# A change to a kernel

A Trainium2 kernel in Tile for eight cores. Each change is traced through the code before it is run; then its result is given, and at the end why.

## The inputs

From the reference program:

~~~python
D_MODEL = 1024
BATCH = 1
SEQ = 2048
DEPTH = 1
N_MIXERS = 4
EPS = 1e-6
CONV_WIDTH = 31
HGRN_EXPAND = 128
HGRN_HEADS = D_MODEL // HGRN_EXPAND
HGRN_CHUNK = 64
POOL_WINDOWS = (2, 4, 8, 16)
POOL_GROUPS = len(POOL_WINDOWS)
POOL_DIM = D_MODEL // POOL_GROUPS
SB_HEADS = 16
SB_HEAD_DIM = D_MODEL // SB_HEADS
SB_BLOCK = 128
MOE_GROUPS = 4
MOE_EXPERTS_PER_GROUP = 8
MOE_EXPERTS = MOE_GROUPS * MOE_EXPERTS_PER_GROUP
MOE_TOP_K = 2
MOE_HIDDEN = D_MODEL // 2
MOE_BLOCK = 128
kernel_name = "hybrid_interleaved_conv_hgrn2_pool_stickbreak_hmoe"
_drawn_inputs = setup_float32
def setup_float32(seed: int = 0) -> dict:
    key = jax.random.key(0)
    ks = iter(jax.random.split(key, 40))
    def nrm(shape, scale):
        return jax.random.normal(next(ks), shape, jnp.float32) * scale
    D = D_MODEL
    NA, NB, NC, ND = (_n_layers_of(m) for m in range(N_MIXERS))
    inv = D ** -0.5
    E, F = MOE_EXPERTS, MOE_HIDDEN
    return {
        "x": nrm((BATCH, SEQ, D), 1.0),
        "c": nrm((BATCH, D), 1.0),
        "ada_w": nrm((DEPTH, D, 6 * D), 0.5 * inv),
        "ada_b": nrm((DEPTH, 6 * D), 0.02),
        "norm_mix_g": 1.0 + nrm((DEPTH, D), 0.05),
        "norm_ffn_g": 1.0 + nrm((DEPTH, D), 0.05),
        "final_g": 1.0 + nrm((D,), 0.05),
        "conv_w_in": nrm((NA, D, 2 * D), inv),
        "conv_b_in": nrm((NA, 2 * D), 0.02),
        "conv_w_dw": nrm((NA, CONV_WIDTH, D), CONV_WIDTH ** -0.5),
        "conv_b_dw": nrm((NA, D), 0.02),
        "conv_ln_g": 1.0 + nrm((NA, D), 0.05),
        "conv_ln_b": nrm((NA, D), 0.02),
        "conv_w_out": nrm((NA, D, D), inv),
        "hgrn_w_in": nrm((NB, D, 4 * D), inv),
        "hgrn_lb_logits": nrm((DEPTH, D), 0.5),
        "hgrn_norm_g": 1.0 + nrm((NB, D), 0.05),
        "hgrn_w_out": nrm((NB, D, D), inv),
        "pool_w": nrm((NC, POOL_GROUPS, POOL_DIM, POOL_DIM), POOL_DIM ** -0.5),
        "pool_b": nrm((NC, D), 0.02),
        "pool_scale": 1.0 + nrm((NC, D), 0.1),
        "sb_w_qkv": nrm((ND, D, 3 * D), inv),
        "sb_w_out": nrm((ND, D, D), inv),
        "moe_w_rg": nrm((DEPTH, D, MOE_GROUPS), inv),
        "moe_b_rg": nrm((DEPTH, MOE_GROUPS), 0.01),
        "moe_w_re": nrm((DEPTH, D, E), inv),
        "moe_b_re": nrm((DEPTH, E), 0.01),
        "moe_w_gate": nrm((DEPTH, E, D, F), inv),
        "moe_w_up": nrm((DEPTH, E, D, F), inv),
        "moe_w_down": nrm((DEPTH, E, F, D), F ** -0.5),
    }
def setup_float32(seed=0):
    import zlib
    import numpy as np
    out = dict(_drawn_inputs(seed))
    spreads = {}
    factors = {'ada_b': 2.886,
     'norm_mix_g': 4.592,
     'norm_ffn_g': 3.051,
     'conv_b_in': 8.0,
     'conv_b_dw': 7.935,
     'conv_ln_g': 4.365,
     'conv_ln_b': 8.0,
     'moe_b_rg': 8.0,
     'moe_b_re': 8.0}
    for name, (base, spread) in spreads.items():
        noise = np.random.default_rng([zlib.crc32(name.encode()), seed]).standard_normal(out[name].shape)
        drawn = base * np.exp(spread * noise) if base else spread * noise
        out[name] = __import__('jax').numpy.asarray(drawn.astype(out[name].dtype))
    for name, factor in factors.items():
        out[name] = (out[name] * factor).astype(out[name].dtype)
    return out
def setup_inputs():
    return {k: jnp.asarray(v).astype(jnp.bfloat16) for k, v in setup_float32(0).items()}
~~~

## The kernel

This version passes the check below. Parts that the changes do not touch are left out, as marked.

~~~python
import numpy as np
from concourse import mybir
import concourse.bass as bass
from concourse.libnrt import PhysicalAddress, get_dma_mask_from_physical, logical_to_physical_core_id
BF = mybir.dt.bfloat16
F32 = mybir.dt.float32
F16 = mybir.dt.float16
I32 = mybir.dt.int32
U32 = mybir.dt.uint32
AX = ("core_a", "core_b", "hbm")
ALU = mybir.AluOpType
AF = mybir.ActivationFunctionType
GROUP = [list(range(8))]
EPS = 1e-6
NEG = -1e30
def input_shard_spec():
    return {"ada_w": (None, None, AX)}
def kernel(tc, ins, outs):
    nc = tc.nc
    out = outs[0]
    V, S, G, T = nc.vector, nc.scalar, nc.gpsimd, nc.tensor
    pid = nc.partition_id()
# ... lines 23 to 29 left out
    hbuf = nc.dram_tensor("hbuf", [2048, 1024], BF)
    ybuf = nc.dram_tensor("ybuf", [2048, 1024], BF)
    rbuf = nc.dram_tensor("rbuf", [2048, 1024], BF)
    ubuf = nc.dram_tensor("ubuf", [1024, 292], F16)
    keep = tc.sbuf_pool(name="keep", bufs=1)
    kp = keep.__enter__()
    def kt(shape, dt, name):
        return kp.tile(shape, dt, name=name)
# ... lines 38 to 56 left out
    V.memset(mhalf[:], -0.5)
    def rsqrt(ap):
        G.tensor_tensor(ap, ap, mhalf[:, 0:ap.shape[-1]], ALU.pow)
    W = []
# ... lines 61 to 70 left out
    VT = kt([128, 128], F32, "VT")
# ... lines 72 to 76 left out
    SL = [kt([128, 512], F16, f"sl{i}") for i in range(2)]
    ysb = [kt([128, 1024], BF, f"ysb{i}") for i in range(6)]
    zz = kt([128, 512], BF, "zz")
# ... lines 80 to 84 left out
    wob = r1p.tile([128, 8, 1024], BF, name="wob")
    wo = wob[:].bitcast(F16)
    yT = r1p.tile([128, 8, 256], F16, name="yT")
    r2 = tc.sbuf_pool(name="r2", bufs=1, side="right")
    r2p = r2.__enter__()
    win = r2p.tile([128, 8, 2048], BF, name="win")
    hT = r2p.tile([128, 8, 289], F16, name="hT")
    U = r2p.tile([128, 8, 292], F16, name="U")
    U4 = r2p.tile([128, 8, 4, 284], F16, name="U4")
    wdT = r2p.tile([128, 8, 32], BF, name="wdT")
    wS = r2p.tile([128, 4, 8, 8], BF, name="wS")
    i4 = r2p.tile([128, 32], BF, name="i4")
    g1h = r2p.tile([128, 1024], F16, name="g1h")
    D = r2p.tile([128, 8, 4, 8, 32], BF, name="D")
# ... lines 99 to 102 left out
    ada = cp.tile([128, 8, 768], BF, name="ada")
    vrow = cp.tile([128, 128], BF, name="vrow")
    xh = cp.tile([32, 1024], BF, name="xh")
    wdr = cp.tile([31, 1024], BF, name="wdr")
# ... lines 107 to 111 left out
    for n, cnt in vecs:
        off[n] = r0
        r0 += cnt
    def load_vec(n, q):
        ap = ins[n]
        src = ap[:] if len(ap.shape) == 1 else ap[0, :]
        cnt = dict(vecs)[n]
        q.dma_start(out=vrow[off[n]:off[n] + cnt, :], in_=src.rearrange("(k p) -> k p", p=128))
    crow = cp.tile([8, 128], BF, name="crow")
    hoff = ((pid + 7) % 8) * 256 + 224
    def load_ada(h):
        nc.sync.dma_start(out=ada[:, 4 * h:4 * h + 4, :],
                          in_=ins["ada_w"][0, 512 * h:512 * h + 512, :].rearrange("(k p) f -> p k f", p=128))
# ... lines 125 to 135 left out
    w_in = ins["conv_w_in"][0]
    def load_win(c):
        for half in range(2):
            c0 = half * 1024 + c * 256
            nc.sync.dma_start(out=win[:, :, c0:c0 + 256], in_=w_in[:, c0:c0 + 256].rearrange("(k p) f -> p k f", p=128))
    load_win(0)
    def load_w(g, n):
        src = ins[("moe_w_gate", "moe_w_up", "moe_w_down")[n]]
        nc.sync.dma_start(out=W[g][n][:], in_=src[0, bass.ds(pid + g * 8, 1), :, :].rearrange("a (k p) f -> p (a k) f", p=128))
    def rowcast(halves, items):
        for n, dst in items:
            for h in range(2):
                for kk in range(4):
                    k = 4 * h + kk
                    for x, src in enumerate((bhi, blo)):
                        T.matmul(halves[h][:, kk * 128:(kk + 1) * 128], src[:, n, k:k + 1].to_broadcast([128, 128]), id16[:],
                                 start=(x == 0), stop=(x == 1))
                S.activation(dst[:, h * 512:(h + 1) * 512], halves[h], AF.Copy)
    with tc.psum_pool(name="psA", bufs=1) as pp:
        pm = pp.tile([128, 2, 512], F32, name="pm")
        pcv = pp.tile([128, 256], BF, name="pcv")
        T.transpose(pcv[:, 128:136], crow[:], idb[0:8, 0:8])
        cT = cp.tile([128, 8], F32, name="cT")
        V.tensor_copy(cT[:], pcv[:, 128:136])
        sg = cp.tile([128, 8], F32, name="csg")
        S.activation(sg[:], cT[:], AF.Sigmoid)
        cs = cp.tile([128, 8], F32, name="cs")
        V.tensor_tensor(cs[:], cT[:], sg[:], ALU.mult)
        chl = cp.tile([128, 8, 2], F16, name="chl")
# ... lines 165 to 171 left out
        mymod = cp.tile([128, 6], F32, name="mymod")
        V.tensor_reduce(mymod[:], pm[:, :, 0:12].rearrange("p h (t n) -> p t h n", n=2), mybir.AxisListType.XY, ALU.add)
        amod = cp.tile([128, 8, 6], F32, name="amod")
# ... lines 175 to 179 left out
        nc.sync.dma_start(out=wr[:, :, 4:36], in_=ins["moe_w_re"][0].rearrange("(k p) f -> p k f", p=128))
        nc.sync.dma_start(out=br[:, 0:4], in_=ins["moe_b_rg"][:, :])
        nc.sync.dma_start(out=br[:, 4:36], in_=ins["moe_b_re"][:, :])
        pw = pp.tile([128, 8, 32], BF, name="pwd")
        for k in range(8):
# ... lines 185 to 187 left out
        ss = cp.tile([128, 3], F32, name="ss")
        V.memset(ss[:], 1.0)
        jk = cp.tile([128, 1024], BF, name="jkp")
# ... lines 191 to 193 left out
        rs = cp.tile([128, 3], F32, name="rs")
        V.tensor_scalar(rs[:], ss[:], 1.0 / 1024, EPS, ALU.mult, ALU.add)
        rsqrt(rs[:])
        xs = cp.tile([128, 3, 1024], F16, name="xs")
        V.tensor_scalar(xs[:, 0, :], xo[:, 0, :], rs[:, 0:1], None, ALU.mult)
        S.activation(xs[:, 1, :], xo[:, 1, :], AF.Copy, scale=rs[:, 1:2])
        V.tensor_scalar(xs[0:32, 2, :], xh[:], rs[0:32, 2:3], None, ALU.mult)
        for t_ in [zz] + SL + ysb:
            tc.keep_in_program_order(V.memset(t_[:], 0.0))
        px = [pp.tile([128, 2, 512], F16, name=f"px{kk}") for kk in range(4)]
        for k in range(8):
# ... lines 205 to 210 left out
        for n in range(8):
            T.matmul(pm[:, 0, :], id16[:], xs[:, n % 2, 0:512], start=True, stop=True)
        with tc.collective(replica_groups=GROUP, shared_outs=[amod[:]], sems=1) as cc:
            cc.remote_dma_broadcast_einops(amod[:], mymod[:], remote_sem=cc.sems[0], repeat="R p f -> S p R f")
            cc.wait_inc(cc.sems[0], 16, acquire=[amod[:]])
        V.tensor_tensor(modT[:], amod[:].rearrange("p r f -> p (r f)"), VT[:, off["ada_b"]:off["ada_b"] + 48], ALU.add)
        sh1, sc1, g1, sh2, sc2, g2 = [modT[:, 8 * s:8 * s + 8] for s in range(6)]
        A1 = cp.tile([128, 8], F32, name="A1")
# ... lines 219 to 226 left out
        fgc = VT[:, off["final_g"]:off["final_g"] + 8]
        for n, src in enumerate((g1, A2[:], sh2, g2, fgc)):
            V.tensor_copy(bcol[:, n, :], src)
        V.tensor_copy(bhi[:], bcol[:])
        V.tensor_tensor(blo[:], bcol[:], bhi[:], ALU.subtract)
# ... lines 232 to 239 left out
        for k in range(8):
            (V if k in (0, 1, 3) else G).tensor_tensor(
                D[:, k], i4[:, None, None, :].to_broadcast([128, 4, 8, 32]), wS[:, :, k, :, None].to_broadcast([128, 4, 8, 32]), ALU.mult)
    r3.__exit__(None, None, None)
    r4 = tc.sbuf_pool(name="r4", bufs=1, side="right")
    r4p = r4.__enter__()
    y16 = r4p.tile([128, 8, 256], F16, name="y16")
    ysq = r4p.tile([128, 8, 256], BF, name="ysq")
    rl = r4p.tile([128, 2, 2, 128], F16, name="rl")
    st = r4p.tile([128, 4, 2], F32, name="st")
    z16 = r4p.tile([128, 128], F16, name="z16")
    V.memset(z16[:], 0.0)
    wk = r4p
    bin_ = VT[:, off["conv_b_in"]:off["conv_b_in"] + 16]
    psC = tc.psum_pool(name="psC", bufs=1)
    ppc = psC.__enter__()
    Y = [ppc.tile([128, 2, 256], F32, name=f"Y{i}") for i in range(4)]
    wk2p = tc.sbuf_pool(name="wk2", bufs=2, side="right")
    wk2 = wk2p.__enter__()
    units = [Y[u % 4][:, u // 4, :] for u in range(8)]
    bdw, lng, lnb = [VT[:, off[n]:off[n] + 8] for n in ("conv_b_dw", "conv_ln_g", "conv_ln_b")]
    def conv(u):
        for m_ in range(8):
            for i in range(4):
                T.matmul(units[u][32 * i:32 * i + 32, :], D[:, u, i, m_, :], U4[:, u, i, 4 * m_:4 * m_ + 256],
                         start=(m_ == 0), stop=(m_ == 7), tile_position=(0, 32 * i))
        V.tensor_scalar(y16[:, u, :], units[u], bdw[:, u:u + 1], None, ALU.add)
        S.activation(ysq[:, u, :], units[u], AF.Square, bias=bdw[:, u:u + 1])
    with tc.psum_pool(name="psB", bufs=2) as pp:
        for ct in range(8):
            pa = pp.tile([128, 289], F32, name="pa")
            pg = pp.tile([128, 289], F32, name="pg")
            for ps, c0 in ((pg, 1024), (pa, 0)):
                for k in range(8):
                    T.matmul(ps[:], win[:, k, c0 + ct * 128:c0 + (ct + 1) * 128], hT[:, k, :], start=(k == 0), stop=(k == 7))
            bb = wk2.tile([128, 2], F32, name="bb")
            V.tensor_tensor(bb[:, 1:2], pg[:, 288:289], bin_[:, 8 + ct:9 + ct], ALU.add)
            sgt = wk2.tile([128, 288], F32, name="sgt")
            S.activation(sgt[:], pg[:, 0:288], AF.Sigmoid, bias=bb[:, 1:2])
            V.tensor_tensor(bb[:, 0:1], pa[:, 288:289], bin_[:, ct:ct + 1], ALU.add)
            V.scalar_tensor_tensor(U[:, ct, 0:288], pa[:, 0:288], bb[:, 0:1], sgt[:], ALU.add, ALU.mult)
            V.tensor_scalar(U[:, ct, 0:32], U[:, ct, 0:32], pidt[:, 1:2], None, ALU.mult)
            nc.sync.dma_start(out=ubuf[ct * 128:ct * 128 + 128, :], in_=U[:, ct, :])
            if ct in (1, 3, 5, 6, 7):
                c0 = ct - 1 if ct < 6 else ct
                for s_ in range(4):
                    q = G if ct < 6 else (nc.sync, nc.scalar)[s_ % 2]
                    q.dma_start(out=U4[32 * s_:32 * s_ + 32, c0:ct + 1, :, :].rearrange("c k i x -> c (k i) x"),
                                      in_=ubuf[c0 * 128:ct * 128 + 128, s_ + 2:s_ + 286].rearrange("(k c) x -> c k x", c=32))
            if ct == 1:
                rowcast([Y[n][:].rearrange("p a b -> p (a b)") for n in (2, 3)], ((0, g1h),))
            if 2 <= ct < 6:
                for k in (2 * ct - 4, 2 * ct - 3):
                    tc.keep_in_program_order(V.tensor_tensor(wo[:, k, :], wob[:, k, :], g1h[:], ALU.mult))
            if ct >= 3:
                conv(ct - 3)
    V.tensor_copy(W[0][0][0:1, 0, 0:8], U4[0:1, 7, 0, 0:8])
    for g in range(2):
        for n in range(3):
            load_w(g, n)
    with tc.psum_pool(name="psD", bufs=1) as pp:
        pst = pp.tile([128, 4], F32, name="pst")
        plt = pp.tile([128, 2, 2, 128], F32, name="pln")
        RC = [pp.tile([128, 512], F32, name=f"rc{i}") for i in range(2)]
        T.matmul(pst[:], z16[:], ones16[:, 0:4], start=True, stop=False)
        def stats(u):
            for t in range(2):
                for x, (src, one) in enumerate(((y16, ones16), (ysq, onesb))):
                    T.matmul(pst[:, 2 * x + t:2 * x + t + 1], src[:, u, t * 128:(t + 1) * 128], one[:, 0:1], start=False,
                             stop=(u == 7 and x == 1 and t == 1))
        for u in range(4):
            stats(u)
        conv(5)
        stats(4)
        rowcast([r_[:] for r_ in RC], ((1, A2b), (2, B2b)))
        tc.keep_in_program_order(V.tensor_copy(wr32[:], wr[:]))
        tc.keep_in_program_order(V.tensor_copy(br32[:], br[:]))
        tc.keep_in_program_order(V.tensor_tensor(wrA[:], wr32[:], A2[:, :, None].to_broadcast([128, 8, 36]), ALU.mult))
        T.matmul(RC[0][:, 0:36], ones32[0:1, :], br32[:], start=True, stop=False)
        for k in range(8):
            T.matmul(RC[0][:, 0:36], bcol[:, 2, k:k + 1].to_broadcast([128, 128]), wr32[:, k, :], start=False, stop=(k == 7))
        tc.keep_in_program_order(V.tensor_copy(browb[:], RC[0][:, 0:36]))
        for u in range(6, 8):
            conv(u)
# ... lines 324 to 330 left out
        V.tensor_tensor(st[:, 2, :], st[:, 1, :], st[:, 2, :], ALU.subtract)
        V.tensor_scalar(st[:, 2, :], st[:, 2, :], 0.0, EPS, ALU.max, ALU.add)
        rsqrt(st[:, 2, :])
        V.scalar_tensor_tensor(st[:, 3, :], st[:, 0, :], -1.0, st[:, 2, :], ALU.mult, ALU.mult)
        for t in range(2):
            dl = wk2.tile([128, 2, 128], F32, name="dl")
# ... lines 337 to 342 left out
        for t in range(2):
            c = slice(128 * t, 128 * t + 128)
            zc = wk2.tile([128, 8, 128], F16, name="zc")
            tc.keep_in_program_order(V.tensor_tensor(zc[:], y16[:, :, c], rl[:, t, 0:1, :].to_broadcast([128, 8, 128]), ALU.mult))
            tc.keep_in_program_order(V.tensor_tensor(zc[:], zc[:], rl[:, t, 1:2, :].to_broadcast([128, 8, 128]), ALU.add))
            for u in range(8):
                S.activation(yT[:, u, c], zc[:, u, :], AF.Silu, scale=lng[:, u:u + 1], bias=lnb[:, u:u + 1])
# ... lines 350 to 352 left out
    r2.__exit__(None, None, None)
    late = tc.sbuf_pool(name="late", bufs=1, side="right")
    lp = late.__enter__()
    x2 = lp.tile([128, 2, 1024], F32, name="x2")
    hi = lp.tile([128, 2, 1024], BF, name="hi")
    for g in range(2, 4):
        W[g] = [lp.tile([128, 8, 512], BF, name=f"wg{g}"), lp.tile([128, 8, 512], BF, name=f"wu{g}"), lp.tile([128, 4, 1024], BF, name=f"wd{g}")]
    for n in range(3):
        load_w(2, n)
    wpool = tc.sbuf_pool(name="work", bufs=2, side="right")
    wk = wpool.__enter__()
    aroute = kt([128, 8, 2, 4], F32, "aroute")
    route = kt([128, 2, 4], F32, "route")
    wgt = kt([128, 2, 2], F32, "wgt")
    iota4 = kt([128, 8], F32, "iota4")
    G.iota(iota4[:], [[1, 8]], base=0, channel_multiplier=0, allow_small_or_imprecise_dtypes=True)
    junk2 = wk.tile([128, 1024], BF, name="junk2")
    gp = wk.tile([128, 2, 8], F32, name="gp")
    V.memset(gp[:], NEG)
    V.memset(route[:], 0.0)
    with tc.psum_pool(name="psE", bufs=1) as pp, \
            tc.collective(replica_groups=GROUP, shared_outs=[hbuf[:, :], aroute[:]], sems=2) as cc:
        po = [[pp.tile([128, 512], F32, name=f"po{i}{n}") for n in range(2)] for i in range(2)]
        s2s = [wk.tile([128, 1], F32, name="s2") for _ in range(2)]
        def normed(i):
            h2 = wk.tile([128, 1024], F32, name="h2")
            for n in range(2):
                c = slice(n * 512, (n + 1) * 512)
                tc.keep_in_program_order(V.scalar_tensor_tensor(h2[:, c], po[i][n][:], s2s[i][:], A2b[:, c], ALU.mult, ALU.mult))
                tc.keep_in_program_order(V.tensor_tensor(hi[:, i, c], h2[:, c], B2b[:, c], ALU.add))
            cc.remote_dma_broadcast_einops(hbuf[:, :].rearrange("(R i p) f -> i p R f", R=8, p=128)[i], hi[:, i, :],
                                           remote_sem=cc.sems[0], repeat="R p f -> S p R f")
        for i in range(2):
# ... lines 386 to 390 left out
        hlT = [wk.tile([128, 8, 128], F32, name="hlT") for _ in range(2)]
        plt = pp.tile([128, 2, 36], F32, name="pl")
        pl = [plt[:, i, :] for i in range(2)]
        for i in range(2):
            sq = wk.tile([128, 2], F32, name="sq")
# ... lines 396 to 403 left out
            for n in range(2):
                pt = pp.tile([128, 4, 128], F32, name=f"pt{(2 * i + n) % 3}")
# ... lines 406 to 415 left out
        L = wk.tile([128, 2, 36], F32, name="L")
# ... lines 417 to 419 left out
        gm = wk.tile([128, 2, 8], F32, name="gm")
        gi = wk.tile([128, 2, 8], U32, name="gi")
# ... lines 422 to 426 left out
        oh = wk.tile([128, 2, 4], F32, name="oh")
        V.tensor_tensor(oh[:], iota4[:, None, 0:4].to_broadcast([128, 2, 4]), route[:, :, 0:1].to_broadcast([128, 2, 4]), ALU.is_equal)
        ing4 = wk.tile([128, 2, 4, 8], F32, name="ing4")
        V.tensor_tensor(ing4[:], L[:, :, 4:36].rearrange("p i (g e) -> p i g e", g=4), oh[:, :, :, None].to_broadcast([128, 2, 4, 8]), ALU.mult)
        ing = wk.tile([128, 2, 8], F32, name="ing")
        V.tensor_reduce(ing[:], ing4[:].rearrange("p i g e -> p i e g"), mybir.AxisListType.X, ALU.add)
        v8 = wk.tile([128, 2, 8], F32, name="v8")
        i8 = wk.tile([128, 2, 8], U32, name="i8")
# ... lines 435 to 442 left out
        dd = wk.tile([128, 2, 6], F32, name="dd")
        tc.keep_in_program_order(V.tensor_tensor(dd[:, :, 0:4], gp[:, :, 0:4], gm[:, :, 0:1].to_broadcast([128, 2, 4]), ALU.subtract))
        V.tensor_tensor(dd[:, :, 4], v8[:, :, 0], v8[:, :, 1], ALU.subtract)
        V.tensor_tensor(dd[:, :, 5], v8[:, :, 1], v8[:, :, 0], ALU.subtract)
        sp = wk.tile([128, 2, 6], F32, name="sp")
        sn = wk.tile([128, 2, 4], F32, name="sn")
# ... lines 449 to 453 left out
        se = wk.tile([128, 2, 1], F32, name="se")
        V.tensor_reduce(se[:], sn[:], mybir.AxisListType.X, ALU.add)
        V.reciprocal(se[:], se[:])
        for i in range(2):
            V.tensor_scalar(wgt[:, i, :], sp[:, i, 4:6], se[:, i, :], 0.5, ALU.mult, ALU.mult)
        cc.wait_inc(cc.sems[1], 16, acquire=[aroute[:]])
        cc.wait_inc(cc.sems[0], 32, acquire=[hbuf[:, :]])
    wpool.__exit__(None, None, None)
    r1.__exit__(None, None, None)
    mpool = tc.sbuf_pool(name="moe", bufs=1)
    mp = mpool.__enter__()
    xg = mp.tile([128, 12, 1024], BF, name="xg")
    xsT = [mp.tile([128, 8, 512], BF, name=f"xsT{i}") for i in range(2)]
    hid = [mp.tile([128, 4, 512], BF, name=f"hid{i}") for i in range(2)]
    g2b, fgb = lp.tile([128, 1024], F32, name="g2b"), A2b
    psG = tc.psum_pool(name="psG", bufs=1)
    psg = psG.__enter__()
    PG = [psg.tile([128, 512], F32, name=f"pgt{i}") for i in range(2)]
    PU = [psg.tile([128, 512], F32, name=f"put{i}") for i in range(2)]
    PD = [psg.tile([128, 512], F32, name=f"pdt{i}") for i in range(2)]
    S.activation(hid[0][0:1, 0, 0:8], zz[0:1, 0:8], AF.Silu)
    io128 = kt([128, 128], F32, "io128")
    G.iota(io128[:], [[1, 128]], base=0, channel_multiplier=0, allow_small_or_imprecise_dtypes=True)
# ... lines 477 to 483 left out
    G.iota(cofs[:], [[0, 4], [128, 4]], base=0, channel_multiplier=0, allow_small_or_imprecise_dtypes=True)
    rt = aroute[:].rearrange("p r i f -> p (r i) f")
    m = kt([128, 17, 4], F16, "m")
    V.memset(m[:], 0.0)
    pos = kt([128, 16, 4], F32, "pos")
    tot = kt([1, 4], F32, "tot")
    cnt = kt([1, 4, 4], I32, "cnt")
    flag = kt([1, 2], I32, "flag")
    qofs = kt([128, 16], F32, "qofs")
    G.iota(qofs[:], [[128, 8], [0, 2]], base=1, channel_multiplier=0, allow_small_or_imprecise_dtypes=True)
    q1 = kt([128, 16], F32, "q1")
    mf = kt([128, 16, 4], F16, "mf")
    ri = kt([128, 2, 2], I32, "ri")
    gidx = kt([128, 16], I32, "gidx")
    sidx = kt([128, 16], I32, "sidx")
    ipool = tc.sbuf_pool(name="idx", bufs=1)
    ip = ipool.__enter__()
    it = {}
    def itile(shape, dt, name):
        if name not in it:
            it[name] = ip.tile(shape, dt, name=name)
        return it[name]
    def positions(ps):
        mine = itile([128, 16], F16, "mine")
        m2 = itile([128, 16], F16, "m2")
        V.tensor_scalar(mine[:], rt[:, :, 1], pidt[:, 0:1], None, ALU.is_equal)
        V.tensor_scalar(m2[:], rt[:, :, 2], pidt[:, 0:1], None, ALU.is_equal)
        V.tensor_tensor(mine[:], mine[:], m2[:], ALU.add)
        V.tensor_tensor(mf[:], iota4[:, None, 0:4].to_broadcast([128, 16, 4]), rt[:, :, 0:1].to_broadcast([128, 16, 4]), ALU.is_equal)
        V.tensor_tensor(m[:, 0:16, :], mf[:], mine[:, :, None].to_broadcast([128, 16, 4]), ALU.mult)
        pc = ps[:, 0:68].rearrange("p (j g) -> p j g", g=4)
        T.matmul(pc, tri16[:], m[:], start=True, stop=False)
        for j in range(16):
            T.matmul(pc[:, j + 1:17, :], ones16[:], m[:, j:j + 1, :].to_broadcast([128, 16 - j, 4]), start=False, stop=(j == 15))
        V.tensor_copy(pos[:], pc[:, 0:16, :])
        S.activation(tot[:], pc[0:1, 16, :], AF.Copy)
        pq = ps[:, 68:84]
        T.matmul(pq, tri16[:], mine[:], start=True, stop=False)
        T.matmul(pq[:, 1:16:2], ones16[:], mine[:, 0:16:2], start=False, stop=True)
    def sendrows(ps):
        pq = ps[:, 68:84]
        qs = itile([128, 16], F32, "qs")
        V.tensor_tensor(q1[:], pq, qofs[:], ALU.add)
        V.tensor_scalar(qs[:], pq, 128.0, 896.0, ALU.is_ge, ALU.mult)
        V.tensor_tensor(q1[:], q1[:], qs[:], ALU.add)
    def returns(ps):
        eq = itile([128, 2, 2, 8], F32, "eq")
        V.tensor_tensor(eq[:], iota4[:, None, None, :].to_broadcast([128, 2, 2, 8]), route[:, :, 1:3, None].to_broadcast([128, 2, 2, 8]),
                        ALU.is_equal)
        ind = itile([128, 2, 8], F16, "ind")
        V.tensor_tensor(ind[:], eq[:, :, 0, :], eq[:, :, 1, :], ALU.add)
        pr = ps[:, 84:100].rearrange("p (i c) -> p i c", i=2)
        T.matmul(pr, tri16[:], ind[:], start=True, stop=False)
        T.matmul(pr[:, 1, :], ones16[:], ind[:, 0, :], start=False, stop=True)
        V.tensor_tensor(eq[:], eq[:], pr[:, :, None, :].to_broadcast([128, 2, 2, 8]), ALU.mult)
        rp = itile([128, 2, 2], F32, "rp")
        V.tensor_reduce(rp[:], eq[:], mybir.AxisListType.X, ALU.add)
        rq = itile([128, 2, 2], F32, "rq")
        V.tensor_scalar(rq[:], rp[:], 128.0, 896.0, ALU.is_ge, ALU.mult)
        V.scalar_tensor_tensor(rp[:], route[:, :, 1:3], 128.0, rp[:], ALU.mult, ALU.add)
        V.tensor_tensor(rq[:], rq[:], rp[:], ALU.add)
        V.tensor_copy(ri[:], rq[:])
        i8 = itile([128, 16, 8], F16, "i8")
        i9 = itile([128, 16, 8], F16, "i9")
        for t_, f in ((i8, 1), (i9, 2)):
            V.tensor_tensor(t_[:], iota4[:, None, :].to_broadcast([128, 16, 8]), rt[:, :, f:f + 1].to_broadcast([128, 16, 8]), ALU.is_equal)
        V.tensor_tensor(i8[:], i8[:], i9[:], ALU.add)
        pe = itile([128, 16, 4, 8], F16, "pe")
        V.tensor_tensor(pe[:], mf[:, :, :, None].to_broadcast([128, 16, 4, 8]), i8[:, :, None, :].to_broadcast([128, 16, 4, 8]), ALU.mult)
        pn = ps[0:1, 100:356]
        for i in range(2):
            T.matmul(pn.rearrange("p (d x) -> p d x", d=8), ones16[:, 0:1],
                     pe[:].rearrange("p (d i) g c -> p d i (g c)", i=2)[:, :, i, :], start=(i == 0), stop=(i == 1))
        ce = itile([1, 32], F32, "ce")
        cp = itile([1, 64], F32, "cp")
        V.tensor_reduce(ce[:], pn.rearrange("p (d x) -> p x d", d=8), mybir.AxisListType.X, ALU.add)
        V.tensor_reduce(cp[:].rearrange("p (d c) -> p d c", d=8), pn.rearrange("p (d g c) -> p d c g", d=8, g=4), mybir.AxisListType.X, ALU.add)
        fl = itile([1, 2], F32, "fl")
        V.tensor_reduce(fl[:, 0:1], ce[:], mybir.AxisListType.X, ALU.max)
        V.tensor_reduce(fl[:, 1:2], cp[:], mybir.AxisListType.X, ALU.max)
        V.tensor_scalar(fl[:, 0:1], fl[:, 0:1], 512.0, None, ALU.is_gt)
        V.scalar_tensor_tensor(fl[:, 1:2], fl[:, 1:2], 128.0, fl[:, 0:1], ALU.is_gt, ALU.max)
        V.tensor_copy(flag[:], fl[:])
    def build(r, pp):
        mm = itile([128, 16, 4], F32, "mm")
        V.scalar_tensor_tensor(mm[:], pos[:], 512.0 * (r + 1), m[:, 0:16, :], ALU.is_lt, ALU.mult)
        if r:
            V.scalar_tensor_tensor(mm[:], pos[:], 512.0 * r, mm[:], ALU.is_ge, ALU.mult)
        tt = itile([128, 16, 4], F32, "tt")
        V.scalar_tensor_tensor(tt[:], pos[:], -512.0 * r, gofs[:], ALU.add, ALU.add)
        V.tensor_tensor(tt[:], tt[:], mm[:], ALU.mult)
        slot = itile([128, 16], F32, "slot")
        V.tensor_reduce(slot[:], tt[:], mybir.AxisListType.X, ALU.add)
        sloti = itile([128, 16], I32, "sloti")
        V.tensor_scalar(sloti[:], slot[:], -1.0, None, ALU.add)
        hi7 = itile([128, 16], I32, "hi7")
        V.tensor_scalar(hi7[:], sloti[:], 7, None, ALU.logical_shift_right)
        lo7 = itile([128, 16], I32, "lo7")
        V.tensor_scalar(lo7[:], sloti[:], 127, None, ALU.bitwise_and)
        lo7f = itile([128, 16], F32, "lo7f")
        V.tensor_copy(lo7f[:], lo7[:])
        oB = itile([128, 16, 16], F16, "oB")
        V.tensor_tensor(oB[:], io128[:, None, 0:16].to_broadcast([128, 16, 16]), hi7[:, :, None].to_broadcast([128, 16, 16]), ALU.is_equal)
        oBt = itile([128, 16, 2, 16], F16, "oBt")
        for x, v_ in enumerate((tok1, q1)):
            V.tensor_tensor(oBt[:, :, x, :], oB[:], v_[:, :, None].to_broadcast([128, 16, 16]), ALU.mult)
        oA = itile([128, 16, 128], F16, "oA")
        for j in range(16):
            (G if j > 12 else V).tensor_scalar(oA[:, j, :], io16[:], lo7f[:, j:j + 1], None, ALU.is_equal)
        pi = pp.tile([128, 2, 16], F32, name="pi")
        for j in range(16):
            T.matmul(pi[:], oA[:, j, :], oBt[:, j], start=(j == 0), stop=(j == 15))
        V.tensor_scalar(gidx[:], pi[:, 0, :], -1.0, 0.0, ALU.add, ALU.max)
        V.tensor_scalar(sidx[:], pi[:, 1, :], -1.0, None, ALU.add)
        cf = itile([1, 4, 4], F32, "cf")
        tr_ = itile([1, 4], F32, "totr")
        V.tensor_scalar(tr_[:], tot[:], -512.0 * r, None, ALU.add)
        V.tensor_tensor(cf[:], tr_[:, :, None].to_broadcast([1, 4, 4]), cofs[:], ALU.is_gt)
        V.tensor_scalar(cf[:], cf[:], 127.0, 1.0, ALU.mult, ALU.add)
        V.tensor_scalar(cf[:, :, 0], tr_[:], 1.0, 512.0, ALU.max, ALU.min)
        V.tensor_copy(cnt[:], cf[:])
    ENG = ((T, mybir.EngineType.PE), (S, mybir.EngineType.Activation), (V, mybir.EngineType.DVE))
    def chunk(c, src):
        G.indirect_dma_start(xg[:, c % 12, :], None, src[:, :], bass.IndirectOffsetOnAxis(ap=gidx[:, c:c + 1], axis=0))
    def widths(engs):
        for eng, et in engs:
            for g in range(4):
                _, ns = nc.values_load_multi_w_load_instructions(cnt[0:1, g, :], engines=(et,), min_val=1, max_val=512)
                reg = eng.shape_register
                eng.move_shape([reg(4 * g + c) for c in range(4)], [[(1, ns[0])]] + [[(1, n), (128, 4)] for n in ns[1:]])
                if eng is T:
                    eng.move_shape([reg(16 + 3 * g + c) for c in range(3)], [[(1, n)] for n in ns[1:]])
                elif eng is S:
                    eng.move_shape([reg(16 + 2 * g + x) for x in range(2)], [[(1, ns[2]), (w, 8)] for w in (128, 512)])
                else:
                    eng.move_shape([reg(16 + 4 * g + x) for x in range(4)],
                                   [[(1, n), (w, 8)] for n in (ns[1], ns[3]) for w in (128, 512)])
    def experts(pt, key, src):
        sh = lambda ap, eng, i: ap.shape_from_register(eng.shape_register(i))
        ycount = [0]
        def trans(g):
            for c in range(4):
                p_ = pt[c % 2]
                f = (lambda ap: sh(ap, T, 15 + 3 * g + c)) if c else (lambda ap: ap)
                for k in range(8):
                    T.matmul(f(p_[:, k, :]), xg[:, (4 * g + c) % 12, k * 128:(k + 1) * 128], f(idb[:]), start=True, stop=True, is_transpose=True)
                dst = xsT[g % 2][:, :, c * 128:(c + 1) * 128]
                if c % 2:
                    V.tensor_copy(sh(dst, V, 17 + 4 * g + c - 1), sh(p_[:], V, 16 + 4 * g + c - 1))
                elif c:
                    S.activation(sh(dst, S, 17 + 2 * g), sh(p_[:], S, 16 + 2 * g), AF.Copy)
                else:
                    S.activation(dst, p_[:], AF.Copy)
        def gate_up(g):
            for mt in range(4):
                pg, pu, sl = PG[mt % 2], PU[mt % 2], SL[mt % 2]
                for ps, w in ((pg, W[g][0]), (pu, W[g][1])):
                    for k in range(8):
                        T.matmul(sh(ps[:], T, 4 * g), w[:, k, mt * 128:(mt + 1) * 128], sh(xsT[g % 2][:, k, :], T, 4 * g),
                                 start=(k == 0), stop=(k == 7))
                S.activation(sh(sl[:], S, 4 * g), sh(pg[:], S, 4 * g), AF.Silu)
                V.tensor_tensor(hid[g % 2][:, mt, :], pu[:], sl[:], ALU.mult)
        def down(g):
            for c in (3, 2, 1, 0):
                f = (lambda ap, eng: sh(ap, eng, 4 * g + c)) if c else (lambda ap, eng: ap)
                y = ysb[ycount[0] % 6]
                pd = (PD, (PG[0], PU[0]))[c % 2]
                ycount[0] += 1
                for h in range(2):
                    for mt in range(4):
                        T.matmul(f(pd[h][:], T), hid[g % 2][:, mt, c * 128:(c + 1) * 128], f(W[g][2][:, mt, h * 512:(h + 1) * 512], T),
                                 start=(mt == 0), stop=(mt == 3))
                    if h:
                        S.activation(f(y[:, 512:1024], S), f(pd[h][:], S), AF.Copy)
                    else:
                        V.tensor_copy(f(y[:, 0:512], V), f(pd[h][:], V))
                sc = G.indirect_dma_start(hbuf[:, :], bass.IndirectOffsetOnAxis(ap=sidx[:, 4 * g + c:4 * g + c + 1], axis=0), y[:], None,
                                          bounds_check=2047, oob_is_err=False)
                tc.declare_no_dep(sc.ins, group=key, reason="distinct rows")
                tc.add_to_no_dep_group(key, sc.ins)
        trans(0)
        for c in range(12, 16):
            chunk(c, src)
        gate_up(0)
        for g in range(4):
            if g < 3:
                trans(g + 1)
            down(g)
            if g < 3:
                gate_up(g + 1)
    with tc.psum_pool(name="psF", bufs=1) as pp:
        ps = pp.tile([128, 512], F32, name="ps")
        positions(ps)
        sendrows(ps)
        build(0, pp)
        for c in range(12):
            chunk(c, hbuf)
        returns(ps)
        for t_ in PG + PU:
            tc.keep_in_program_order(T.matmul(t_[:], zz[:, 0:128], zz[:], start=True, stop=True))
        for n, dst in ((3, g2b), (4, fgb)):
            for h in range(2):
                for kk in range(4):
                    for x, src in enumerate((bhi, blo)):
                        tc.keep_in_program_order(T.matmul(
                            PD[h][:, kk * 128:(kk + 1) * 128], src[:, n, 4 * h + kk:4 * h + kk + 1].to_broadcast([128, 128]), id16[:],
                            start=(x == 0), stop=(x == 1)))
                S.activation(dst[:, h * 512:(h + 1) * 512], PD[h][:], AF.Copy)
        G.tensor_copy(W[3][0][0:1, 0, 0:8], xg[0:1, 11, 0:8])
        for n in range(3):
            load_w(3, n)
        widths(ENG)
    with tc.psum_pool(name="psH", bufs=1) as pp:
        experts([pp.tile([128, 8, 128], BF, name=f"ptx{i}") for i in range(2)], "sc0", hbuf)
    def back(h):
        r_ = slice(1024 * h, 1024 * h + 1024)
        with tc.collective(replica_groups=GROUP, shared_outs=[rbuf[r_, :]], sems=1) as cc:
            cc.remote_dma_broadcast_einops(rbuf[r_, :].rearrange("(R t) f -> R t f", R=8), hbuf[r_, :], remote_sem=cc.sems[0],
                                           rearrange="R (S t) f -> S R t f")
            cc.wait_inc(cc.sems[0], 16, acquire=[rbuf[r_, :]])
    more = nc.values_load(flag[0:1, 1:2], min_val=0, max_val=1)
    with tc.If(more > 0):
        over = nc.values_load(flag[0:1, 0:1], min_val=0, max_val=1)
        with tc.If(over > 0):
            with tc.collective(replica_groups=GROUP, shared_outs=[ybuf[:, :]], sems=1) as cc:
                for i in range(2):
                    cc.remote_dma_broadcast_einops(ybuf[:, :].rearrange("(R i p) f -> i p R f", R=8, p=128)[i], hi[:, i, :],
                                                   remote_sem=cc.sems[0], repeat="R p f -> S p R f")
                cc.wait_inc(cc.sems[0], 32, acquire=[ybuf[:, :]])
            for r in range(1, 4):
                with tc.psum_pool(name=f"psF{r}", bufs=1) as pp:
                    build(r, pp)
                    for c in range(12):
                        chunk(c, ybuf)
                    widths(ENG)
                with tc.psum_pool(name=f"psH{r}", bufs=1) as pp:
                    experts([pp.tile([128, 8, 128], BF, name=f"ptx{r}{i}") for i in range(2)], f"sc{r}", ybuf)
        back(1)
    ipool.__exit__(None, None, None)
    psG.__exit__(None, None, None)
    mpool.__exit__(None, None, None)
    back(0)
    with tc.sbuf_pool(name="fin", bufs=1, side="right") as fp:
        dw = fp.tile([128, 2, 2, 128], F16, name="dw")
        for i in range(2):
            for n in range(2):
                V.tensor_scalar(dw[:, i, n, :], id16[:], wgt[:, i, n:n + 1], None, ALU.mult)
        orecv = fp.tile([128, 8, 2, 1024], BF, name="orecv")
        yy = [[fp.tile([128, 1024], BF, name=f"y{i}{n}") for n in range(2)] for i in range(2)]
        for i in range(2):
            for n in range(2):
                G.indirect_dma_start(yy[i][n][:], None, rbuf[:, :], bass.IndirectOffsetOnAxis(ap=ri[:, i, n:n + 1], axis=0))
        oo = [fp.tile([128, 1024], BF, name=f"oo{i}") for i in range(2)]
        with tc.psum_pool(name="psZ", bufs=1) as pp, \
                tc.collective(replica_groups=GROUP, shared_outs=[orecv[:]], sems=2) as cc:
            for i in range(2):
                acc = fp.tile([128, 1024], F32, name=f"acc{i}")
                pf = pp.tile([128, 1024], F32, name=f"pf{i}")
                for h in range(2):
                    c = slice(512 * h, 512 * h + 512)
                    for n in range(2):
                        T.matmul(pf[:, c], dw[:, i, n, :], yy[i][n][:, c], start=(n == 0), stop=(n == 1))
                    V.tensor_tensor(acc[:, c], pf[:, c], g2b[:, c], ALU.mult)
                    V.tensor_tensor(acc[:, c], acc[:, c], x2[:, i, c], ALU.add)
                jk = fp.tile([128, 1024], BF, name="jk")
                s3 = fp.tile([128, 1], F32, name=f"s3{i}")
# ... lines 750 to 753 left out
                for arm in tc.SwitchCoreId([mybir.EngineType.Pool], n=128):
# ... lines 755 to 759 left out
                    if rank:
                        cc.remote_dma(orecv[:, rank, i, :], oo[i][:], remote_sem=cc.sems[i], pid=pas[0].pnc,
                                      routing_id=pas[0].rid, dma_engine_mask=masks[rank])
                    else:
                        if not i:
                            cc.wait_entry_barrier(synchronizes=[orecv[:]])
                        G.tensor_copy(orecv[:, 0, i, :], oo[i][:])
                        cc.wait_inc(cc.sems[i], sum(bin(k).count("1") for k in masks[1:]), acquire=[orecv[:, :, i, :]])
            with tc.If(pid == 0):
                for i in range(2):
                    nc.sync.dma_start(out=out[0].rearrange("(R i p) f -> i p R f", R=8, p=128)[i], in_=orecv[:, :, i, :])
    late.__exit__(None, None, None)
    keep.__exit__(None, None, None)
~~~

## The check

Each version is built for the chip and then run in the instruction-level simulator with its race detector on. The run must end, and the outputs must be finite and agree with the reference within bounds. A version can fail by a data race, a semaphore race, a deadlock, NaN or inf, wrong values, a read of memory that it has not written, or a refusal by the build. The simulator fills memory that was never written with NaN and refuses most reads of bytes that still belong to an earlier tile. Tile gives a tile its slot at its first write; tiles of one tag take their slots in the order in which the code first writes them, while other ready work may be reordered; a deadlock over slots is found when the kernel is built.

## Change 1, to the kernel above

~~~diff
--- before.py
+++ after.py
@@ -265,6 +265,11 @@
                          start=(m_ == 0), stop=(m_ == 7), tile_position=(0, 32 * i))
         V.tensor_scalar(y16[:, u, :], units[u], bdw[:, u:u + 1], None, ALU.add)
         S.activation(ysq[:, u, :], units[u], AF.Square, bias=bdw[:, u:u + 1])
+    def clear(n):
+        nc.sync.dma_start(out=ybuf[256 * n:256 * n + 256, :].rearrange("(p c) (h f) -> p (c h) f", p=128, h=2),
+                          in_=zz[:, None, :].to_broadcast([128, 4, 512]))
+    clear(0)
+    clear(1)
     with tc.psum_pool(name="psB", bufs=2) as pp:
         for ct in range(8):
             pa = pp.tile([128, 289], F32, name="pa")
@@ -280,6 +285,8 @@
             V.scalar_tensor_tensor(U[:, ct, 0:288], pa[:, 0:288], bb[:, 0:1], sgt[:], ALU.add, ALU.mult)
             V.tensor_scalar(U[:, ct, 0:32], U[:, ct, 0:32], pidt[:, 1:2], None, ALU.mult)
             nc.sync.dma_start(out=ubuf[ct * 128:ct * 128 + 128, :], in_=U[:, ct, :])
+            if ct < 5:
+                clear(ct + 2)
             if ct in (1, 3, 5, 6, 7):
                 c0 = ct - 1 if ct < 6 else ct
                 for s_ in range(4):
@@ -293,6 +300,7 @@
                     tc.keep_in_program_order(V.tensor_tensor(wo[:, k, :], wob[:, k, :], g1h[:], ALU.mult))
             if ct >= 3:
                 conv(ct - 3)
+    clear(7)
     V.tensor_copy(W[0][0][0:1, 0, 0:8], U4[0:1, 7, 0, 0:8])
     for g in range(2):
         for n in range(3):
@@ -528,8 +536,8 @@
         V.tensor_tensor(q1[:], q1[:], qs[:], ALU.add)
     def returns(ps):
         eq = itile([128, 2, 2, 8], F32, "eq")
-        V.tensor_tensor(eq[:], iota4[:, None, None, :].to_broadcast([128, 2, 2, 8]), route[:, :, 1:3, None].to_broadcast([128, 2, 2, 8]),
-                        ALU.is_equal)
+        tc.keep_in_program_order(V.tensor_tensor(
+            eq[:], iota4[:, None, None, :].to_broadcast([128, 2, 2, 8]), route[:, :, 1:3, None].to_broadcast([128, 2, 2, 8]), ALU.is_equal))
         ind = itile([128, 2, 8], F16, "ind")
         V.tensor_tensor(ind[:], eq[:, :, 0, :], eq[:, :, 1, :], ALU.add)
         pr = ps[:, 84:100].rearrange("p (i c) -> p i c", i=2)
@@ -546,7 +554,8 @@
         i8 = itile([128, 16, 8], F16, "i8")
         i9 = itile([128, 16, 8], F16, "i9")
         for t_, f in ((i8, 1), (i9, 2)):
-            V.tensor_tensor(t_[:], iota4[:, None, :].to_broadcast([128, 16, 8]), rt[:, :, f:f + 1].to_broadcast([128, 16, 8]), ALU.is_equal)
+            tc.keep_in_program_order(V.tensor_tensor(
+                t_[:], iota4[:, None, :].to_broadcast([128, 16, 8]), rt[:, :, f:f + 1].to_broadcast([128, 16, 8]), ALU.is_equal))
         V.tensor_tensor(i8[:], i8[:], i9[:], ALU.add)
         pe = itile([128, 16, 4, 8], F16, "pe")
         V.tensor_tensor(pe[:], mf[:, :, :, None].to_broadcast([128, 16, 4, 8]), i8[:, :, None, :].to_broadcast([128, 16, 4, 8]), ALU.mult)
@@ -562,7 +571,7 @@
         V.tensor_reduce(fl[:, 0:1], ce[:], mybir.AxisListType.X, ALU.max)
         V.tensor_reduce(fl[:, 1:2], cp[:], mybir.AxisListType.X, ALU.max)
         V.tensor_scalar(fl[:, 0:1], fl[:, 0:1], 512.0, None, ALU.is_gt)
-        V.scalar_tensor_tensor(fl[:, 1:2], fl[:, 1:2], 128.0, fl[:, 0:1], ALU.is_gt, ALU.max)
+        V.tensor_scalar(fl[:, 1:2], fl[:, 1:2], 128.0, None, ALU.is_gt)
         V.tensor_copy(flag[:], fl[:])
     def build(r, pp):
         mm = itile([128, 16, 4], F32, "mm")
@@ -603,8 +612,8 @@
         V.tensor_scalar(cf[:, :, 0], tr_[:], 1.0, 512.0, ALU.max, ALU.min)
         V.tensor_copy(cnt[:], cf[:])
     ENG = ((T, mybir.EngineType.PE), (S, mybir.EngineType.Activation), (V, mybir.EngineType.DVE))
-    def chunk(c, src):
-        G.indirect_dma_start(xg[:, c % 12, :], None, src[:, :], bass.IndirectOffsetOnAxis(ap=gidx[:, c:c + 1], axis=0))
+    def chunk(c):
+        G.indirect_dma_start(xg[:, c % 12, :], None, hbuf[:, :], bass.IndirectOffsetOnAxis(ap=gidx[:, c:c + 1], axis=0))
     def widths(engs):
         for eng, et in engs:
             for g in range(4):
@@ -618,7 +627,7 @@
                 else:
                     eng.move_shape([reg(16 + 4 * g + x) for x in range(4)],
                                    [[(1, n), (w, 8)] for n in (ns[1], ns[3]) for w in (128, 512)])
-    def experts(pt, key, src):
+    def experts(pt, key):
         sh = lambda ap, eng, i: ap.shape_from_register(eng.shape_register(i))
         ycount = [0]
         def trans(g):
@@ -657,13 +666,13 @@
                         S.activation(f(y[:, 512:1024], S), f(pd[h][:], S), AF.Copy)
                     else:
                         V.tensor_copy(f(y[:, 0:512], V), f(pd[h][:], V))
-                sc = G.indirect_dma_start(hbuf[:, :], bass.IndirectOffsetOnAxis(ap=sidx[:, 4 * g + c:4 * g + c + 1], axis=0), y[:], None,
+                sc = G.indirect_dma_start(ybuf[:, :], bass.IndirectOffsetOnAxis(ap=sidx[:, 4 * g + c:4 * g + c + 1], axis=0), y[:], None,
                                           bounds_check=2047, oob_is_err=False)
                 tc.declare_no_dep(sc.ins, group=key, reason="distinct rows")
                 tc.add_to_no_dep_group(key, sc.ins)
         trans(0)
         for c in range(12, 16):
-            chunk(c, src)
+            chunk(c)
         gate_up(0)
         for g in range(4):
             if g < 3:
@@ -677,7 +686,7 @@
         sendrows(ps)
         build(0, pp)
         for c in range(12):
-            chunk(c, hbuf)
+            chunk(c)
         returns(ps)
         for t_ in PG + PU:
             tc.keep_in_program_order(T.matmul(t_[:], zz[:, 0:128], zz[:], start=True, stop=True))
@@ -694,35 +703,31 @@
             load_w(3, n)
         widths(ENG)
     with tc.psum_pool(name="psH", bufs=1) as pp:
-        experts([pp.tile([128, 8, 128], BF, name=f"ptx{i}") for i in range(2)], "sc0", hbuf)
-    def back(h):
-        r_ = slice(1024 * h, 1024 * h + 1024)
-        with tc.collective(replica_groups=GROUP, shared_outs=[rbuf[r_, :]], sems=1) as cc:
-            cc.remote_dma_broadcast_einops(rbuf[r_, :].rearrange("(R t) f -> R t f", R=8), hbuf[r_, :], remote_sem=cc.sems[0],
-                                           rearrange="R (S t) f -> S R t f")
-            cc.wait_inc(cc.sems[0], 16, acquire=[rbuf[r_, :]])
-    more = nc.values_load(flag[0:1, 1:2], min_val=0, max_val=1)
-    with tc.If(more > 0):
-        over = nc.values_load(flag[0:1, 0:1], min_val=0, max_val=1)
-        with tc.If(over > 0):
-            with tc.collective(replica_groups=GROUP, shared_outs=[ybuf[:, :]], sems=1) as cc:
-                for i in range(2):
-                    cc.remote_dma_broadcast_einops(ybuf[:, :].rearrange("(R i p) f -> i p R f", R=8, p=128)[i], hi[:, i, :],
-                                                   remote_sem=cc.sems[0], repeat="R p f -> S p R f")
-                cc.wait_inc(cc.sems[0], 32, acquire=[ybuf[:, :]])
-            for r in range(1, 4):
-                with tc.psum_pool(name=f"psF{r}", bufs=1) as pp:
-                    build(r, pp)
-                    for c in range(12):
-                        chunk(c, ybuf)
-                    widths(ENG)
-                with tc.psum_pool(name=f"psH{r}", bufs=1) as pp:
-                    experts([pp.tile([128, 8, 128], BF, name=f"ptx{r}{i}") for i in range(2)], f"sc{r}", ybuf)
-        back(1)
+        experts([pp.tile([128, 8, 128], BF, name=f"ptx{i}") for i in range(2)], "sc0")
+    over = nc.values_load(flag[0:1, 0:1], min_val=0, max_val=1)
+    with tc.If(over > 0):
+        for r in range(1, 4):
+            with tc.psum_pool(name=f"psF{r}", bufs=1) as pp:
+                build(r, pp)
+                for c in range(12):
+                    chunk(c)
+                widths(ENG)
+            with tc.psum_pool(name=f"psH{r}", bufs=1) as pp:
+                experts([pp.tile([128, 8, 128], BF, name=f"ptx{r}{i}") for i in range(2)], f"sc{r}")
     ipool.__exit__(None, None, None)
     psG.__exit__(None, None, None)
     mpool.__exit__(None, None, None)
-    back(0)
+    with tc.collective(replica_groups=GROUP, shared_outs=[rbuf[:, :]], sems=2) as cc:
+        def back(h):
+            r_ = slice(1024 * h, 1024 * h + 1024)
+            cc.remote_dma_broadcast_einops(rbuf[r_, :].rearrange("(R t) f -> R t f", R=8), ybuf[r_, :], remote_sem=cc.sems[h],
+                                           rearrange="R (S t) f -> S R t f")
+        back(0)
+        more = nc.values_load(flag[0:1, 1:2], min_val=0, max_val=1)
+        with tc.If(more > 0):
+            back(1)
+            cc.wait_inc(cc.sems[1], 16, acquire=[rbuf[1024:2048, :]])
+        cc.wait_inc(cc.sems[0], 16, acquire=[rbuf[0:1024, :]])
     with tc.sbuf_pool(name="fin", bufs=1, side="right") as fp:
         dw = fp.tile([128, 2, 2, 128], F16, name="dw")
         for i in range(2):
~~~

### Trace

1. The diff, in order.
 - New `clear(n)`: a sync-queue DMA from `zz` (zeros) into `ybuf` rows 256n to 256n+255. It is called for 0 and 1 before the `psB` loop, for `ct + 2` when `ct < 5`, and for 7 after the loop.
 - `returns`: the `eq` compare and the `i8`/`i9` compares are wrapped in `tc.keep_in_program_order`.
 - `fl[:, 1:2]` becomes a plain `is_gt` 128, no longer maxed with `fl[:, 0:1]`.
 - `chunk` always gathers from `hbuf`, and `experts` loses `src`.
 - The scatter target changes from `hbuf` to `ybuf`.
 - The second broadcast of `hi` into `ybuf` goes. `over` becomes a top-level `If`.
 - The two return collectives become one, over `rbuf[:, :]`, with `sems=2`. Half 1 is sent and waited for inside an `If` within it.

2. Shape and coverage of `clear`. The destination has 256 × 1024 elements. With `p=128`, `c=2` and `h=2` it has shape [128, 4, 512]. The c stride is 1024 and the h stride 512, so `(c h)` is one dim of step 512 and count 4. The source is `zz[:, None, :].to_broadcast([128, 4, 512])`. Dim 0 is the partitions, the middle dim repeats, and both sides are BF, so there is no cast on a sync DMA. The Trainium skill's DMA page lets a source repeat, and forbids only a destination that names an element twice; here each element is named once. Calls: 0 and 1; ct=0 to 4 give 2 to 6, ct=5 to 7 give none; then 7. That is 0 to 7 once each, all 2048 rows.

3. Who wrote `zz`? `for t_ in [zz] + SL + ysb: tc.keep_in_program_order(V.memset(t_[:], 0.0))` stands inside `psA`, before any `clear`. `zz` lives in `keep`, and its printed later uses only read it: the Silu on `zz[0:1, 0:8]` and the matmuls on `zz`. Tile tracks the write before the DMA read. This closes.

4. Can a clear land after a scatter and erase a row? Both write `ybuf`, a DRAM tensor tracked by Tile, and the clears come first in the code. The exemption is `declare_no_dep(sc.ins, group=key)`, and `add_to_no_dep_group` is called only on scatters, so the clears are outside group `sc0`. The first scatter names `ybuf[:, :]` and waits for all eight clears. Do scatters 2 to 16 wait too? Each is a write outside the clears' group, so its own dependency on the clears stands, and the scatters issue from one Pool queue. No exempt pair contains a clear, so the order holds.

5. Are the scatters themselves distinct? `q1` gives row `c*128 + rank` for ranks up to 128, plus 896 beyond that, and unused slots give `sidx` = -1. `bounds_check=2047, oob_is_err=False` and that arithmetic are untouched. Rounds r=1 to 3 use keys `sc1` to `sc3`; writes of different groups remain ordered by Tile, and they name rows of other positions. `y` ring slots (`ycount % 6`) are unchanged.

6. Does gathering from `hbuf` in later rounds read the right rows? Formerly scatters overwrote `hbuf`, hence the second broadcast into `ybuf`. Now the only writers of `hbuf` are the remote writes of the `psE` collective, closed by `cc.wait_inc(cc.sems[0], 32, acquire=[hbuf[:, :]])`. The removed block's wait of 32 guarded only the removed remote writes. So `hbuf` still holds the normed rows for r=1 to 3, and `gidx` is clamped at 0. No other printed reader wants the results in `hbuf`: the return now reads `ybuf[r_, :]`.

7. Does the return send unwritten bytes? Rows of `ybuf[0:1024]` that no token uses hold the clear's zeros. The same applies to 1024 to 2047 when half 1 is sent. The clear supplies what `hbuf`'s full contents formerly did. The send reads after scatters and clears through Tile's tracking of `ybuf`.

8. The two flags. `ce` sums each expert over sources; `over` is any above 512. `cp` counts (source, destination) pairs; `more` is any above 128. Could `over` be 1 with `more` 0 and lose rows? Then all pairs are at most 128, so every send row lies below 1024, and the extra rounds still run because `over` is no longer nested in `more`. They finish before `back(0)` in the code. With `more` 1 and `over` 0, the ranks of 128 and beyond go to rows from 1024 in round 0, and half 1 is sent. Both 1 combines these. Values match what `ri` reads: the same plus-896 rule is in `rq`. In `V.tensor_scalar(fl[:, 1:2], fl[:, 1:2], 128.0, None, ALU.is_gt)` the operands are F32 in SBUF, the same form as the line above it; `flag` copies both columns.

9. Can cores disagree on the branch and hang? `flag` derives from `pn`, built from `mf` and `i8`, which come from `rt`, the view of `aroute` broadcast to every core. The input carries no `pidt`. Every core holds the same counts, so all take the same branch: either 8 cores send half 1 and wait 16, or none does.

10. The merged collective's semaphores. `back(0)` raises `sems[0]` and `back(1)` raises `sems[1]`; the waits are 16 on each, equal to the old count of one `back`. Separate semaphores keep half-1 increments from filling the half-0 wait. Order on one core: send half 0, load `more`, perhaps send half 1 and wait on `sems[1]`, then wait on `sems[0]`. Does the wait on `sems[1]` need something behind `sems[0]`? Each peer sends half 1 without waiting for half 0, so no cycle arises. With `more` 0, `sems[1]` gets no increment and no wait.

11. Is a conditional use inside an open collective coherent? The last collective already issues `cc.remote_dma` and `cc.wait_inc` inside `SwitchCoreId` arms, with waits only in the arms where `rank` is 0, so conditional sends and waits have printed precedent. Here the first transfer, `back(0)`, is unconditional, so entry is established on every core before the branch. How the collective's exit treats `sems[1]` after a conditional wait is not printed; the residual risk sits there.

12. Readers of `rbuf`. The gathers take `rbuf[:, :]` by `ri`, after both acquires: 0:1024 always, 1024:2048 in the branch. When `more` is 0, every rank is below 128, so `ri` stays below 1024 and the unwritten half is never touched.

13. The pinned V instructions. `eq` needs `iota4` and `route`; `i8`/`i9` need `iota4` and `rt`. All come earlier in the code, and nothing before them waits for `returns`. Their tiles are single cached `itile` names, with no slot rotation. The pin follows program order, which is itself a feasible order, so it adds no cycle.

14. Space: `clear` allocates nothing, and no new PSUM or SBUF tile appears. `flag` and `zz` live in `keep`, which is still open at `values_load`, after `ipool` and `mpool` close.

15. Weighing. No step leads to a failure. The riskiest new access is the send of all of `ybuf[0:1024]`, partly unscattered; it is closed by the eight clears covering 2048 rows and by the scatters' exemption covering only their own group. The conditional half within one collective is the remaining doubt. The forecast is that the version passes.

Verdict before the run: it passes the check (chance of passing: 82 in 100).

### Result

The version passed the check.

## Why change 1 passed

A near version produced NaN or inf:

~~~text
concourse.bass_interp.WorkerFailure: Worker process crashed during simulation: 4 (exit code 1), 7 (exit code 1)
Worker 4 raised bass_rust.NonfiniteError: ybuf has 92160 nan elements, 70.3125%
(The other workers' errors are in this exception's `raised`, and on stderr.)
~~~

From that version to this one:

~~~diff
--- before.py
+++ after.py
@@ -266,4 +266,9 @@
         V.tensor_scalar(y16[:, u, :], units[u], bdw[:, u:u + 1], None, ALU.add)
         S.activation(ysq[:, u, :], units[u], AF.Square, bias=bdw[:, u:u + 1])
+    def clear(n):
+        nc.sync.dma_start(out=ybuf[256 * n:256 * n + 256, :].rearrange("(p c) (h f) -> p (c h) f", p=128, h=2),
+                          in_=zz[:, None, :].to_broadcast([128, 4, 512]))
+    clear(0)
+    clear(1)
     with tc.psum_pool(name="psB", bufs=2) as pp:
         for ct in range(8):
@@ -281,4 +286,6 @@
             V.tensor_scalar(U[:, ct, 0:32], U[:, ct, 0:32], pidt[:, 1:2], None, ALU.mult)
             nc.sync.dma_start(out=ubuf[ct * 128:ct * 128 + 128, :], in_=U[:, ct, :])
+            if ct < 5:
+                clear(ct + 2)
             if ct in (1, 3, 5, 6, 7):
                 c0 = ct - 1 if ct < 6 else ct
@@ -294,4 +301,5 @@
             if ct >= 3:
                 conv(ct - 3)
+    clear(7)
     V.tensor_copy(W[0][0][0:1, 0, 0:8], U4[0:1, 7, 0, 0:8])
     for g in range(2):
~~~

The riskiest point is that the return sends all of `ybuf[r_, :]`, although scatters write only the rows that tokens use. In the earlier kernel the buffer sent was `hbuf`, fully written by the broadcast of `hi`. Now the zeros come from `clear`, called for 0, 1, then `ct + 2` for ct 0 to 4, then 7: eight blocks of 256 rows, all 2048. The scatters follow in program order, and `declare_no_dep` covers only a scatter's own group, so no clear can land over a scattered row.

The near version differs only in lacking `clear` and its calls. Its worker 4 found `ybuf has 92160 nan elements, 70.3125%`. That is 90 rows of 1024 out of 131072 elements, a 128-row slice: the size of one destination's share in `rearrange="R (S t) f -> S R t f"`. The other 38 rows were written. In the printed code only that send reads `ybuf`. The deciding rule, that unwritten memory holds NaN in the simulator, is stated in the check and confirmed by the message. The order comes from the code.

Gathers in rounds 1 to 3 keep valid inputs because scatters now leave `hbuf` alone.

On a chip. No chip run of this version is shown, and a pass in the simulator leaves that open.

The trace in hindsight. Steps 2, 4 and 7 decided it: full coverage, clears before scatters, zeros under unused rows.

Step 10 is false in "sems[1] gets no increment and no wait": `cc.wait_inc` is a declaration, and the join pads the arm without it, so a dependent after the join, the gather from `rbuf[:, :]`, waits for 16 either way. Its "send half 1 and wait on `sems[1]`, then wait on `sems[0]`" is false too: by default nothing executes or blocks at either place. Step 9's "wait 16, or none does" errs in the same way: only the sends depend on the branch, while the later gather waits for the joined count on every core.

Step 5's "for ranks up to 128, plus 896 beyond that" is false at 128: `ALU.is_ge` adds 896 from rank 128 itself, as step 8 says.

Step 11 left the collective's exit open. The pass settles the merged collective in the arms that ran; which arms ran is not shown.

To carry over. When a scatter is moved to a fresh buffer that is later sent whole, check that every row is written before the send, and that the fill stays ordered before the scatters despite their no-dependency group.
